# A change to a kernel

A Trainium2 kernel in Tile. Each change is traced through the code before it is run; then its result is given, and at the end why.

## The inputs

From the reference program:

~~~python
D_MODEL = 1024
BATCH = 1
SEQ = 256
DEPTH = 2
N_MIXERS = 4
GROUP_WIDTH = D_MODEL // N_MIXERS
HEADS = 4
HEAD_DIM = GROUP_WIDTH // HEADS
CONV_WIDTH = 3
SGU_CHUNK = 128
GLA_KEY_DIM = HEAD_DIM // 2
GLA_GATE_RANK = 16
GLA_GATE_NORMALIZER = 16.0
LA_CHUNK = 16
D_FF = 2816
N_EXPERTS = 8
TOP_K = 2
D_FF_EXPERT = 3584
N_MOD = 6
N_DENSE_LAYERS = (DEPTH + 1) // 2
N_MOE_LAYERS = DEPTH // 2
EPS = 1e-6
PROJ_SIZES = (
    GROUP_WIDTH, GROUP_WIDTH, GROUP_WIDTH,
    GROUP_WIDTH, GROUP_WIDTH,
    HEADS * GLA_KEY_DIM, HEADS * GLA_KEY_DIM, GROUP_WIDTH,
    GLA_GATE_RANK, GROUP_WIDTH,
    GROUP_WIDTH, GROUP_WIDTH, GROUP_WIDTH, GROUP_WIDTH,
)
IN_PROJ_WIDTH = sum(PROJ_SIZES)
N_HEADS = 16
HEAD_DIM_2 = D_MODEL // N_HEADS
HD = N_HEADS * HEAD_DIM_2
ROT_DIM = HEAD_DIM_2 // 4
ROPE_THETA = 500000.0
Q_BLOCK = 128
N_KV_GROUPS = 2
HEADS_PER_GROUP = N_HEADS // N_KV_GROUPS
CMP_LEN = 32
CMP_STRIDE = 16
CMP_HIDDEN = 256
SLC_LEN = 64
SLC_TOPK = 16
WIN = 512
def setup_inputs(seed=0):
    out = dict(first_inputs(seed))
    for name, value in second_inputs(seed + 1).items():
        if name != "x":
            out[name + "_2"] = value
    return out
def setup_inputs(seed=0):
    import zlib
    import numpy as np
    out = dict(_drawn_inputs(seed))
    spreads = {}
    factors = {'norm_ffn_g': 3.015,
     'sgu_norm_g': 8.0,
     'sgu_b': 8.0,
     'gla_b_gate': 5.515,
     'gla_norm_g': 7.513,
     'hgrn_lower_bounds': 3.35,
     'hgrn_norm_g': 8.0,
     'a_norm_2': 4.768,
     'a_b_f_2': 2.891,
     'a_q_gain_2': 8.0,
     'a_k_gain_2': 7.142,
     'kv_norm_2': 8.0,
     'kc_pe_2': 22.148,
     'vc_pe_2': 63.003,
     'kc_gain_2': 8.0,
     'ks_gain_2': 8.0,
     'kw_gain_2': 8.0,
     'b_norm_2': 8.0,
     'b_b_gate_2': 46.884,
     'b_q_gain_2': 8.0,
     'f_norm_2': 2.698,
     'f_conv_b_2': 5.654}
    for name, (base, spread) in spreads.items():
        noise = np.random.default_rng([zlib.crc32(name.encode()), seed]).standard_normal(out[name].shape)
        drawn = base * np.exp(spread * noise) if base else spread * noise
        out[name] = jnp.asarray(drawn.astype(out[name].dtype))
    for name, factor in factors.items():
        out[name] = (out[name] * factor).astype(out[name].dtype)
    return out
~~~

## The kernel

This version passes the check below. Parts that the changes do not touch are left out, as marked.

~~~python
from contextlib import ExitStack, contextmanager
import numpy as np
import concourse.bass as bass
import concourse.tile as tile
from concourse import mybir
from concourse._compat import with_exitstack
FT = mybir.dt.float32
FR = mybir.dt.float32r
BF = mybir.dt.bfloat16
I32 = mybir.dt.int32
U32 = mybir.dt.uint32
AF = mybir.ActivationFunctionType
OP = mybir.AluOpType
AX = mybir.AxisListType
P = 128
T = 256
D = 1024
NE = 8
# ... lines 19 to 26 left out
def _ts1024(w):
    return w.reshape(-1, 2, P, D).transpose(0, 2, 1, 3).reshape(-1, P, 2048)
def _kcol(w):
    return w.reshape(-1, P, w.shape[1]).transpose(1, 0, 2)
class Cols:
    def __init__(self):
        self.at, self.parts, self.n, self.early = {}, [], 0, 0
# ... lines 34 to 38 left out
        self.at[name] = (self.n, a.shape[1])
        self.n += a.shape[1]
        self.parts.append(a)
    def array(self):
        return np.ascontiguousarray(np.concatenate(self.parts, 1).astype(np.float32, copy=False))
# ... lines 44 to 110 left out
SHAPES = {n: np.zeros(s, np.float32) for n, s in dict(
    c=(1, D), norm_mix_g=(2, D), norm_ffn_g=(2, D), b_ada=(2, 6 * D), conv_w=(2, 3, 256), gla_b_gate=(2, P),
    gla_norm_g=(2, 64), hgrn_norm_g=(2, 64), hgrn_lower_bounds=(2, 256), gla_w_gate=(2, 16, P), f_conv_b_2=(2, 5632), f_conv_w_2=(2, 3, 5632),
    final_norm_g=(D,), a_norm_2=(1, D), a_q_gain_2=(1, 64), a_k_gain_2=(1, 64), kc_gain_2=(64,), ks_gain_2=(64,), kw_gain_2=(64,), b_q_gain_2=(1, 64),
# ... lines 115 to 118 left out
def pack(a):
    a = {k: np.asarray(v) for k, v in a.items()}
    o = {"x": a["x"].reshape(T, D), "w_ada": a["w_ada"]}
# ... lines 122 to 136 left out
    o["kvg"] = a["kv_norm_2"].reshape(1, D)
# ... lines 138 to 140 left out
    for n in ("1", "3"):
        w = a["moe_w" + n][0].reshape(NE, 2, 4, P, 7, 512).transpose(0, 4, 1, 3, 2, 5)
        o["moe" + n] = w.reshape(NE, 14, P, 2048)
    o["moe2"] = a["moe_w2"][0].reshape(NE, 14, 2, P, D).transpose(0, 1, 3, 2, 4).reshape(NE, 14, P, 2048)
# ... lines 145 to 148 left out
    w = a["kv_w_2"].reshape(D, 6, P)
    o["kv_w"] = np.concatenate([_ws(w[:, 0:2].reshape(D, 256)), _ws(w[:, [2, 4]].reshape(D, 256)),
                                _ts256(w[:, [3, 5]].reshape(D, 256))])
# ... lines 152 to 155 left out
    o["b_in"] = _ws(w[:, :D].reshape(D, 2, 8, 64).transpose(0, 2, 1, 3).reshape(D, D))
    o["b_g"] = _kcol(w[:, D:])
    o["b_out"] = _ts1024(a["b_w_out_2"][0].reshape(2, 8, 64, D).transpose(1, 0, 2, 3).reshape(D, D))
# ... lines 159 to 163 left out
class Stream:
# ... lines 165 to 170 left out
        self.held = 0
        self.across, self.AHEAD, self.pinned = False, -1, 0
        self.lent, self.other, self.until = [], [], 0
    def lend(self, tiles):
        self.lent += tiles
        self.load(self.held + self.RAW)
    def add(self, ap, halves=True):
        self.units.append((ap, halves))
    def load(self, upto):
        while self.loaded < len(self.units):
            if self.loaded < upto + len(self.other):
                t = [self.rawp.tile([P, 2048], FT, name="raw", tag="raw")]
# ... lines 183 to 192 left out
    def split_to(self, n, pool=False):
        n = min(n, self.SPLIT - self.pinned) - sum(self.across <= self.units[h // 2][1] for h in range(self.used, self.cut))
        while n > 0 and self.cut < 2 * len(self.units):
            u, h = divmod(self.cut, 2)
            if self.units[u][1]:
# ... lines 198 to 203 left out
                self.nc.scalar.copy(hi, src)
                (self.nc.gpsimd if pool else self.nc.vector).tensor_tensor(lo, src, hi.bitcast(FT), op=OP.subtract)
# ... lines 206 to 222 left out
        before, self.AHEAD = self.AHEAD, -1
# ... lines 224 to 243 left out
class Core:
    TAIL = 4
    FILL = [1, 1, 1, 1, 1, 1, 1, 2, 2, 2, 2, 1], [3], [1] * 17 + [0] * 5, [3], [1] + [0] * 11
    def __init__(self, ctx, tc, a, out, stop=None):
# ... lines 248 to 254 left out
        self.mine = self.part.enter_context(tc.tile_pool(name="first", bufs=1, side="right"))
        self.psum = pool("psum", bufs=8, space=bass.MemoryType.PSUM)
# ... lines 257 to 264 left out
    def row(self, ap):
        self.names += 1
        t = self.mine.tile([P, D], FT, name=f"row{self.names}", tag="row", bufs=3)
# ... lines 268 to 271 left out
        ps = self.ps("warm")
# ... lines 273 to 275 left out
    def spread(self, row, cols):
        for c in range(2):
# ... lines 278 to 281 left out
            self.nc.scalar.copy(row[:, c * 512:(c + 1) * 512], ps)
    def ps(self, name="ps"):
        self.names += 1
        return self.psum.tile([P, 512], FT, name=f"{name}{self.names}", tag="ps")
    def w(self, shape, name, dtype=FT, bufs=1):
        self.names += 1
        n = 4 * int(np.prod(shape[1:]))
        tag = next(t for t in self.classes if t >= n)
        if self.own and tag == 4096:
            return self.own.pool.tile(shape, dtype, name=f"{name}_{self.names}", tag="own", bufs=5)
        return self.work.tile(shape, dtype, name=f"{name}_{self.names}", tag=f"c{tag}", bufs=self.classes[tag])
# ... lines 293 to 304 left out
    def phase(self, name, side="left", **classes):
        self.shut()
        self.open = ExitStack()
        self.classes = {int(k[1:]): n for k, n in classes.items()}
        self.work = self.open.enter_context(self.tc.tile_pool(name=name, bufs=1, reuse_waits="tile", side=side))
# ... lines 310 to 327 left out
    def split_into(self, hi, lo, src, hi_eng="v"):
        if hi_eng == "v":
            self.nc.vector.tensor_copy(hi, src)
        else:
            self.nc.scalar.copy(hi, src)
        self.nc.vector.tensor_tensor(lo, src, hi.bitcast(FT), op=OP.subtract)
    def rms(self, out, ss, scale, bias):
# ... lines 335 to 337 left out
        a = self.nrm.tile([P, 3 * n], FT, name=f"rm{self.names}", tag="rs", bufs=4)
# ... lines 339 to 347 left out
    def rows(self):
        self.names += 1
        return (self.nrm.tile([P, 4], FT, name=f"st{self.names}", tag="st", bufs=4),
                self.nrm.tile([P, D], FT, name=f"xn{self.names}", tag="xn", bufs=2))
    def turn_rows(self, xn, c):
        ps = self.ps("tr").rearrange("p (k t) -> p k t", k=4)
# ... lines 354 to 356 left out
    def feat(self, tt, c, ps, gain, shift):
# ... lines 358 to 361 left out
        if shift is not None:
            self.names += 1
            tmp = self.nrm.tile([P, 4, P], FT, name=f"tf{self.names}", tag="tf", bufs=2)
# ... lines 365 to 370 left out
        late = c == 0 and shift is not None
        if not late:
            nc.scalar.copy(hi, tmp)
        sub = v if tt or shift is None else nc.gpsimd
        def rest():
            if late:
                v.tensor_copy(hi, tmp)
            sub.tensor_tensor(lo, tmp, hi.bitcast(FT), op=OP.subtract)
# ... lines 379 to 392 left out
    def summed(self, tt, row, n):
# ... lines 394 to 396 left out
        if n == 0:
            self.nc.vector.tensor_scalar(st[:, 2:3], st[:, 0:1], 1.0 / D, EPS, op0=OP.mult, op1=OP.add)
    def scaled(self, tt, row, then):
        st, xn = row
        self.rms(st[:, 3:4], st[:, 1:2], 1.0 / D, st[:, 2:3])
# ... lines 402 to 411 left out
        ps = [[self.turn_rows(xn, c) for c in range(2)] for _, xn in rows]
# ... lines 413 to 477 left out
        ps = self.ps("fu")
# ... lines 479 to 490 left out
        ps = [self.ps("tu"), self.ps("tu")]
# ... lines 492 to 500 left out
    def narrow(self, ap, n, queue=None):
        raw = self.w([P, 8, n], "nw", FT, 1)
# ... lines 503 to 507 left out
        ps = self.ps("nr")[:n, :T]
# ... lines 509 to 518 left out
    def setup(self):
        nc, a, keep = self.nc, self.a, self.keep
        self.kc, self.kv = constants(), vectors(SHAPES)
        self.x = keep.tile([P, 2, D], FT, name="x")
        self.consts = keep.tile([P, self.kc.n], FT, name="consts")
        self.vecs = keep.tile([P, self.kv.n], FT, name="vecs")
# ... lines 525 to 532 left out
        self.eps = keep.tile([P, 1], FT, name="eps")
        self.cT = self.mine.tile([P, 8], FT, name="cT")
# ... lines 535 to 538 left out
        self.modc = self.mine.tile([P, 2, 48], FT, name="modc")
        self.gs = self.mine.tile([P, 2, 2, 8], FT, name="gs")
# ... lines 541 to 545 left out
    def setup_late(self):
        nc = self.nc
        names = ["aqgain", "akgain", "kcgain", "ksgain", "kwgain", "bqgain"] + [n + l for n in ("glag", "hgg") for l in "01"]
        self.gains = self.keep.tile([P, len(names)], FT, name="gains")
# ... lines 550 to 557 left out
    def ada(self, l, g):
        nc = self.nc
        ps = self.ps("ada")
# ... lines 561 to 572 left out
        nc.scalar.copy(row, ps)
# ... lines 574 to 585 left out
        if g > 0:
            v = 2 if g == 1 else 5
            j0 = 0 if g == 1 else 2
            gate = self.row(self.a["rows_b"][l:l + 1, v * D:(v + 1) * D])
# ... lines 590 to 608 left out
    def lower_bounds(self):
        nc = self.nc
        t = self.w([P, 3, 2], "lb")
        self.lb = self.mine.tile([P, 2, 2], FT, name="lbs")
# ... lines 613 to 625 left out
    def linear(self, q, scale, masks, k, la, v, gain, gated, out):
# ... lines 627 to 654 left out
        ps = self.ps("lt")
# ... lines 656 to 659 left out
        nc.scalar.copy(kut.rearrange("p a f -> p (a f)"), ps[:, :2 * nt * P])
        ps = [self.ps("lsc") for _ in range(hg)]
# ... lines 662 to 683 left out
        ps = [self.ps("lkv") for _ in range(4)]
# ... lines 685 to 695 left out
        for i in range(nt):
            for r in range(4):
# ... lines 698 to 701 left out
                else:
                    nc.scalar.copy(o, s)
            self.names += 1
            d = self.mine.tile([P, 64, 16], FT, name=f"ldec{self.names}", tag="row", bufs=3)
            nc.scalar.copy(d, dec[:, None, i * 16:(i + 1) * 16].to_broadcast([P, 64, 16]))
# ... lines 707 to 733 left out
    def mixers(self, l, fill):
# ... lines 735 to 741 left out
        def tok(ps, tag):
            t = self.w([P, 2, 256], tag)
            for tt in range(2):
                nc.scalar.copy(t[:, tt], ps[tt][:, :256])
            return t
        def whole(ps, tag):
            t = self.w([P, 2, T], tag)
            nc.scalar.copy(t, ps)
# ... lines 750 to 764 left out
        ps = unit()
# ... lines 766 to 777 left out
        ps = self.ps("la")
# ... lines 779 to 791 left out
        ps = self.tok_unit()
# ... lines 793 to 806 left out
        ps = self.ps("sgm").rearrange("p (a t) -> p a t", a=2)
# ... lines 808 to 820 left out
        ps = unit()
        v.tensor_tensor(z, ps, z, op=OP.mult)
# ... lines 823 to 830 left out
        ps = unit()
        v.tensor_tensor(cv, ps, cv, op=OP.mult)
# ... lines 833 to 835 left out
    def mixer_weights(self, l, queue):
# ... lines 837 to 839 left out
        w = self.w([P, 4, P], "sguw", FT, 1)
        queue.dma_start(w, a["sgu_w"][l])
        g = self.w([P, 256], "sgug", FT, 1)
        queue.dma_start(g, a["sgu_g"][l:l + 1, :].partition_broadcast(P).rearrange("p a d -> p (a d)"))
        b = self.w([P, 2, P], "sgub", FT, 1)
# ... lines 845 to 918 left out
    def routing(self, l, n):
        nc = self.nc
        gain, shift = self.gs[:, l, n], self.modc[:, l, 24 * n:24 * n + 8]
        rows = []
        for cols, name in ((gain, "gr"), (shift, "sr")):
            rows.append(self.w([P, D], name))
            self.spread(rows[-1], cols)
        bias, weight = self.w([P, 8], "rb"), self.w([P, 8, 8], "rw")
        ps = self.ps("rb")[:, :8]
        for k in range(8):
            nc.tensor.matmul(ps, shift[:, k:k + 1].to_broadcast([P, P]), self.router[:, k], start=k == 0, stop=k == 7)
        nc.scalar.copy(bias, ps)
        nc.gpsimd.tensor_tensor(weight, self.router, gain[:, :, None].to_broadcast([P, 8, 8]), op=OP.mult)
        return rows, weight, bias
    def close_routed(self, acc, items, gate, mod, _):
        nc, v = self.nc, self.nc.vector
        m = nc.tensor.matmul
        (gain, shift), weight, bias = mod
        rows = [self.rows() for _ in range(2)]
        hs = [[t.rearrange("p a b -> p (a b)")[:, tt * D:(tt + 1) * D] for tt in range(2)] for t in self.hT]
        junk, lg = self.ps("sq"), self.ps("lg")
        logits, idx = self.w([P, 2, 8], "logit"), self.w([P, 2, 8], "idx", U32)
        self.routes = self.keep.tile([P, 64], FT, name="routes")
        self.top, self.rank = (self.routes[:, i:i + 16].rearrange("p (t e) -> p t e", t=2) for i in (0, 16))
        self.hot = self.routes[:, 32:].rearrange("p (t i e) -> p t i e", t=2, i=2)
        self.sel = self.keep.tile([P, 2, 8], BF, name="sel")
        def turn(tt, n):
            ps = self.turn_rows(self.x[:, tt], n)
            t = self.nrm.tile([P, 4, P], FT, name=f"xt{tt}{n}", tag="tf", bufs=2)
            nc.scalar.copy(t, ps)
            yield
            for k in range(4):
                m(lg[:, 8 * tt:8 * tt + 8], t[:, k], weight[:, 4 * n + k], start=n + k == 0, stop=n + k == 4)
            yield
        def top(tt):
            v.scalar_tensor_tensor(logits[:, tt], lg[:, 8 * tt:8 * tt + 8], rows[tt][0][:, 3:4], bias, op0=OP.mult, op1=OP.add)
            v.max(self.top[:, tt], logits[:, tt])
            v.max_index(idx[:, tt], self.top[:, tt], logits[:, tt])
        def split(tt, n):
            s = slice(n * 512, (n + 1) * 512)
            self.split_into(hs[0][tt][:, s], hs[1][tt][:, s], rows[tt][1][:, s], "s")
        def scaled(tt):
            st, xn = rows[tt]
            self.rms(st[:, 3:4], st[:, 1:2], 1.0 / D, st[:, 2:3])
            for n in range(2):
                s = slice(n * 512, (n + 1) * 512)
                v.scalar_tensor_tensor(xn[:, s], xn[:, s], st[:, 3:4], shift[:, s], op0=OP.mult, op1=OP.add)
        turns = [turn(tt, n) for tt in range(2) for n in range(2)]
        for tt in range(2):
            st, xn = rows[tt]
            for n in range(2):
                s = slice(n * 512, (n + 1) * 512)
                for i, (g, half, first, last) in enumerate(items):
                    at = 2 * tt + n
                    if at > 1 and i == 1:
                        next(turns[at - 2])
                    if at and i == 3:
                        next(turns[at - 1])
                    self.down_half(acc, g, half, first, last, tt, n)
                if at == 3:
                    top(0)
                self.residual(acc, gate, tt, n, xn, v)
                nc.scalar.activation(junk, self.x[:, tt, s], AF.Square, accum_out=st[:, n:n + 1])
                if n == 0:
                    v.tensor_scalar(st[:, 2:3], st[:, 0:1], 1.0 / D, EPS, op0=OP.mult, op1=OP.add)
                nc.gpsimd.tensor_tensor(xn[:, s], self.x[:, tt, s], gain[:, s], op=OP.mult)
                if tt and n == 0:
                    split(0, 0)
                    split(0, 1)
            if tt == 0:
                scaled(0)
        self.late = [self.row(None) for _ in range(2)]
        for _ in turns[2]:
            pass
        self.warm(4)
        next(turns[3])
        self.warm(4)
        next(turns[3])
        self.warm(9)
        scaled(1)
        self.s.ahead(1, True)
        top(1)
# ... lines 1001 to 1009 stand in the diff
        m(ps[:, 8:16], self.placeb, self.sel[:, 1], start=False, stop=True)
        self.warm(4)
        split(1, 0)
        v.tensor_copy(self.rank, ps[:, :16].rearrange("p (a e) -> p a e", a=2))
        pl = self.places(self.ranks(0) + self.ranks(1))
        split(1, 1)
        return hs, pl
    def weights(self):
        nc, v = self.nc, self.nc.vector
        m = nc.tensor.matmul
        top, hot = self.top, self.hot.rearrange("p t i e -> p (t i) e")
        tw = self.w([P, 2, 4], "tw")
        v.tensor_tensor(tw[:, :, 0:2], top[:, :, 0:2], top[:, :, 0:1].to_broadcast([P, 2, 2]), op=OP.subtract)
        nc.scalar.activation(tw[:, :, 0:2], tw[:, :, 0:2], AF.Exp)
        v.tensor_tensor(tw[:, :, 2:3], tw[:, :, 0:1], tw[:, :, 1:2], op=OP.add)
        v.reciprocal(tw[:, :, 3:4], tw[:, :, 2:3])
        v.tensor_tensor(tw[:, :, 0:2], tw[:, :, 0:2], tw[:, :, 3:4].to_broadcast([P, 2, 2]), op=OP.mult)
        self.comb = self.w([P, 2, 8], "comb")
        for tt in range(2):
            v.tensor_scalar(self.comb[:, tt], hot[:, 2 * tt], tw[:, tt, 0:1], None, op0=OP.mult)
            v.scalar_tensor_tensor(self.comb[:, tt], hot[:, 2 * tt + 1], tw[:, tt, 1:2], self.comb[:, tt],
                                   op0=OP.mult, op1=OP.add)
        ps = self.ps("all")
        for tt in range(2):
            m(ps[:, 0:8], self.oneb.to_broadcast([P, P]), self.sel[:, tt], start=tt == 0, stop=tt == 1)
        most = self.w([P, 1], "most")
        self.most = self.w([P, 1], "mosti", I32)
        v.tensor_reduce(most, ps[:, 0:8], axis=AX.X, op=OP.max)
        v.tensor_copy(self.most, most)
    def ranks(self, e):
        return [self.rank[:, tt, e:e + 1] for tt in range(2)]
    def places(self, rank, base=0.0):
        n = len(rank) // 2
        pl = self.w([P, 2, n, P], "pl", FR)
        for i, r in enumerate(rank):
            self.nc.vector.tensor_scalar(pl[:, i % 2, i // 2], self.cc("iota"), base - 1024, r, op0=OP.add, op1=OP.is_equal)
        return pl
    def turn_places(self, pl, i=0):
        pt = self.aside([P, T], "pt", FR, "tf")
        ps = self.ps("plt")
        for tt in range(2):
            self.nc.tensor.transpose(ps[:, tt * P:(tt + 1) * P], pl[:, tt, i].bitcast(FT), self.cc("ident"))
        self.nc.scalar.copy(pt, ps[:, :T])
        return pt
    def gather(self, pl, h):
        nc = self.nc
        n = pl.shape[2]
        out = [(self.w([P, 8, P], "xh", FR), self.w([P, 8, P], "xl", FR)) for _ in range(n)]
        for c in range(0, 8, 4 // n):
            ps = self.ps("ga").rearrange("p (k e t) -> p k e t", e=n, t=P)
            for k in range(4 // n):
                f = slice((c + k) * P, (c + k + 1) * P)
                for i in range(4):
                    tt, part = divmod(i, 2)
                    nc.tensor.matmul(ps[:, k], h[part][tt][:, f], pl[:, tt], start=i == 0, stop=i == 3)
            for e, (hi, lo) in enumerate(out):
                s = slice(c, c + 4 // n)
                self.split_into(hi[:, s], lo[:, s], ps[:, :, e], "s")
            yield out
    def chunk_mm(self, xg, half):
        ps = self.ps("h")
        for q in range(4):
            wh, wl = (t.rearrange("p (k c) -> p k c", k=2) for t in half())
            for k in range(2):
                j = 2 * q + k
                self.mm3(ps, (xg[0][:, j], xg[1][:, j]), (wh[:, k], wl[:, k]), j == 0, j == 7)
        return ps
    def chunk_gate(self, a, b):
        s = self.aside([P, 512], "es", FT, "xn")
        self.nc.scalar.activation(s, a, AF.Silu)
        self.nc.vector.tensor_tensor(s, b, s, op=OP.mult)
        return s
    def chunk_turn(self, s):
        ps = self.ps("et")
        for k in range(4):
            self.nc.tensor.transpose(ps[:, k * P:(k + 1) * P], s[:, k * P:(k + 1) * P], self.cc("ident"))
        hi, lo = self.w([P, 4, P], "egh", FR), self.w([P, 4, P], "egl", FR)
        f = lambda t: t.rearrange("p k t -> p (k t)")
        self.split_into(f(hi), f(lo), ps, "s")
        return hi, lo
    def chunk_down(self, y, g, half, first, last):
        for k in range(4):
            wh, wl = half()
            for n in range(2):
                self.chunk_step(y, g, (wh, wl), n, k, first, last)
    def chunk_step(self, y, g, w, n, k, first, last):
        s = slice(n * 512, (n + 1) * 512)
        self.mm3(y[n], (g[0][:, k], g[1][:, k]), (w[0][:, s], w[1][:, s]), first and k == 0, last and k == 3)
    def scatter(self, y, pt, comb):
        nc, v = self.nc, self.nc.vector
        hi, lo = self.w([P, D], "yh", FR), self.w([P, D], "yl", FR)
        def split(*halves):
            parts = [slice(n * 512, (n + 1) * 512) for n in halves]
            for n, s in zip(halves, parts):
                v.tensor_tensor(y[n], y[n], self.gate[1, 2][:, s], op=OP.mult)
            for n, s in zip(halves, parts):
                nc.scalar.copy(hi[:, s], y[n])
            for n, s in zip(halves, parts):
                v.tensor_tensor(lo[:, s], y[n], hi[:, s].bitcast(FT), op=OP.subtract)
        def move(tt, n):
            s = slice(n * 512, (n + 1) * 512)
            ps = self.ps("sc")
            for i, t in enumerate((hi, lo)):
                nc.tensor.matmul(ps, pt[:, tt * P:(tt + 1) * P], t[:, s], start=i == 0, stop=i == 1)
            x = self.x[:, tt, s]
            v.scalar_tensor_tensor(x, ps, comb[tt], x, op0=OP.mult, op1=OP.add)
        return split, move
    def experts(self, hs, pl, late, done):
        nc = self.nc
        comb = lambda e: [self.comb[:, tt, e:e + 1] for tt in range(2)]
        half = self.s.half
        self.s.ahead(2)
        *_, xgs = self.gather(pl, hs)
        pt = None
        prev = y = nxt = None
        moves = []
        def finish():
            nonlocal y, moves
            e, c, g, p = prev
            if c == 0:
                y = [self.ps("y"), self.ps("y")]
            self.chunk_down(y, g, half, c == 0, c == 6)
            if c == 6:
                split, move = self.scatter(y, p, comb(e))
                split(0, 1)
                moves = [(move, tt, n) for tt in range(2) for n in range(2)]
        for e in range(NE):
# ... lines 1137 to 1142 stand in the diff
                if pt is None:
                    pt = self.turn_places(pl)
                    self.weights()
                if prev:
                    prev = (prev[0], prev[1], self.chunk_turn(prev[2]), prev[3])
                b = self.chunk_mm(xg, half)
                s = self.chunk_gate(a, b)
                if prev:
                    finish()
                if e < NE - 1 and e % 2:
                    if c == 2:
                        npl = self.places(self.ranks(e + 1) + self.ranks(e + 2))
                    if c == 3:
                        nxt = self.gather(npl, hs)
                    if c > 2:
                        ready = next(nxt)
# ... lines 1159 to 1166 stand in the diff
                pt = npt
                if e % 2:
                    xgs, pl = ready, npl
        g = self.chunk_turn(prev[2])
        self.exp_ln()
        w = self.s.halves(4)
        split, move = self.scatter(y, pt, comb(NE - 1))
        for k in range(4):
            self.chunk_step(y, g, w[k], 0, k, False, True)
        split(0)
        for k in range(4):
            self.chunk_step(y, g, w[k], 1, k, False, True)
            if k == 2:
                move(0, 0)
                self.s.ahead(1, True)
        split(1)
        first, second = done
        first(0, 0, nc.vector)
        move(0, 1)
        first(0, 1, nc.gpsimd)
        for n in range(2):
            move(1, n)
        second()
    def over(self, hs):
        assert not self.s.other
        n = self.nc.values_load(self.most[0:1, 0:1], min_val=0, max_val=T)
        self.more.close()
        self.own = self.stack("over")
        with self.tc.If(n > P):
            with self.tc.For_i(0, NE, 1) as expert:
                self.overflow(expert, hs)
        self.own.close()
        self.own = None
    def overflow(self, e, hs):
        nc = self.nc
        rc = self.w([P, 2, 2], "rc")
        for i, t in enumerate((self.rank, self.comb)):
            for tt in range(2):
                nc.vector.tensor_copy(rc[:, i, tt:tt + 1], t[:, tt, bass.ds(e, 1)])
        col = lambda i: [rc[:, i, tt:tt + 1] for tt in range(2)]
        def halves(name, c):
            for i in range(4):
                raw = self.w([P, D], "oraw")
                nc.sync.dma_start(raw, self.a[name][bass.ds(e, 1), 2 * c + i // 2, :, i % 2 * D:(i % 2 + 1) * D]
                                  .rearrange("o p f -> (o p) f"))
                yield self.split_of(raw, [P, D], "os", "s")
        pl = self.places(col(0), float(P))
        *_, (xg,) = self.gather(pl, hs)
        pt = self.turn_places(pl)
        y = [self.ps("y"), self.ps("y")]
        for c in range(7):
            a = self.chunk_mm(xg, halves("moe1", c).__next__)
            b = self.chunk_mm(xg, halves("moe3", c).__next__)
            self.chunk_down(y, self.chunk_turn(self.chunk_gate(a, b)), halves("moe2", c).__next__, c == 0, c == 6)
        split, move = self.scatter(y, pt, col(1))
        split(0, 1)
        for tt in range(2):
            for n in range(2):
                move(tt, n)
    def exp_ln(self):
        self.nc.scalar.preload_act_table_set("natural_log_exp_and_others")
    def inv_rms(self, y, ms):
        self.inv_newton(y, ms, self.inv_guess(y, ms))
    def inv_guess(self, y, ms):
        nc = self.nc
        t = self.w(list(y.shape), "ir")
        nc.scalar.activation(y, ms, AF.Ln, bias=self.eps)
        nc.scalar.activation(y, y, AF.Exp, scale=-0.5)
        nc.scalar.activation(t, y, AF.Square)
        return t
    def inv_newton(self, y, ms, t):
        v = self.nc.vector
        v.scalar_tensor_tensor(t, ms, EPS, t, op0=OP.add, op1=OP.mult)
        v.scalar_tensor_tensor(y, t, 3.0, y, op0=OP.subtract, op1=OP.mult)
    def mean_norm(self, ps, gain, n=2 * T):
        g = self.mean_norm_in_two(ps, gain, n)
        next(g)
        return next(g)
    def mean_norm_in_two(self, ps, gain, n=2 * T):
        g = self.mean_norm_steps(ps, gain, n)
# ... lines 1247 to 1250 left out
    def mean_norm_steps(self, ps, gain, n=2 * T):
# ... lines 1252 to 1254 left out
        nc.scalar.copy(o, ps[:, :n])
# ... lines 1256 to 1267 left out
    def combined(self, fg, ag):
# ... lines 1269 to 1286 left out
        def norm(tt):
            st, xn = rows[tt]
            self.names += 1
            e = self.nrm.tile([P, 4], FT, name=f"st{self.names}", tag="st", bufs=4)
            v.tensor_tensor(st[:, 0:1], st[:, 0:1], st[:, 1:2], op=OP.add)
            v.tensor_scalar(e[:, 0:1], st[:, 2:3], 1.0 / D, EPS * EPS, op0=OP.mult, op1=OP.add)
            v.scalar_tensor_tensor(e[:, 1:2], st[:, 0:1], EPS / D, e[:, 0:1], op0=OP.mult, op1=OP.add)
            self.rms(e[:, 2:3], st[:, 3:4], 1.0 / D, e[:, 1:2])
# ... lines 1295 to 1298 left out
        def second():
# ... lines 1300 to 1308 left out
            late = norm(1)
            next(late)
            rest = self.turned(0, rows[0][1], then)
            rest[0]()
            next(late, None)
# ... lines 1314 to 1318 left out
        def last(tt):
            st = rows[tt][0]
            self.rms(st[:, 1:2], st[:, 0:1], 1.0 / D, self.eps)
            v.scalar_tensor_tensor(self.x[:, tt], self.x[:, tt], st[:, 1:2], fg, op0=OP.mult, op1=OP.mult)
        return (first, second), last
    def forgetting(self, last, next_norm):
# ... lines 1325 to 1328 left out
        vt = self.w([P, 2, D], "vt")
        def v_unit(u):
# ... lines 1331 to 1333 left out
            for tt in range(2):
                nc.scalar.copy(vt[:, tt, u * 256:(u + 1) * 256], ps[tt][:, :256])
# ... lines 1336 to 1359 left out
        nc.gpsimd.memset(cneg.bitcast(FT), 0.0)
# ... lines 1361 to 1367 left out
        v.scalar_tensor_tensor(cneg[32:48], x[32:48], -8.0, cneg[32:48].bitcast(FT), op0=OP.mult, op1=OP.subtract)
# ... lines 1369 to 1409 left out
        def turn(t):
            pt = []
            for hh in range(2):
# ... lines 1413 to 1416 left out
                nc.scalar.copy(o, ps[:, :3 * P]) if hh else v.tensor_copy(o, ps[:, :3 * P])
# ... lines 1418 to 1461 left out
    def angles(self):
# ... lines 1463 to 1470 left out
        self.cos = self.mine.tile([P, T], FT, name="cos")
        self.sin = self.mine.tile([P, T], FT, name="sin")
# ... lines 1473 to 1488 left out
        ps = self.ps("rp")
# ... lines 1490 to 1496 left out
    def compress(self, raw):
# ... lines 1498 to 1519 left out
        ps = self.ps("cmp")
# ... lines 1521 to 1530 left out
        nc.scalar.copy(x, ps[:64, :256])
# ... lines 1532 to 1539 left out
        ps = self.ps("cmt")
# ... lines 1541 to 1544 left out
        ps = self.ps("kc")
# ... lines 1546 to 1553 left out
        ps = self.ps("vc")
# ... lines 1555 to 1569 left out
    def sparse(self, rows, brow, hT, next_norm):
# ... lines 1571 to 1576 left out
        for tt in range(2):
            nc.scalar.copy(vt[:, tt].rearrange("p b g d -> p (b g d)"), self.first[tt][:, :256])
        ps = self.feat_unit()
        raw = self.w([P, 2, T], "raw")
        nc.scalar.copy(raw.rearrange("p a t -> p (a t)"), ps)
# ... lines 1582 to 1658 left out
        def compressed_turn(u):
# ... lines 1660 to 1664 left out
            nc.scalar.copy(o, ps[:, :T])
# ... lines 1666 to 1688 left out
        def turn(t, tt):
# ... lines 1690 to 1693 left out
            for h in range(1 + tt):
# ... lines 1695 to 1698 left out
                v.tensor_copy(o[:, c], ps) if h else nc.scalar.copy(o[:, c], ps)
# ... lines 1700 to 1753 left out
        more = [[] for _ in range(20)]
        for i, u in ((0, 1), (1, 1), (2, 1), *((2 + j, 2) for j in range(5)), *((6 + j, 3) for j in range(5))):
            more[i].append((query, u))
        for i in range(3):
            more[i].append((keys,))
# ... lines 1759 to 1768 left out
        for i, tt, k in ((11, 0, 0), (11, 0, 1), (12, 0, 2), (13, 0, 3), (15, 1, 0), (15, 1, 1), (16, 1, 2), (17, 1, 3)):
            more[i].append((downs, tt, k))
        for i, u in ((3, 0), (4, 1), (7, 2), (11, 3)):
            for j, f in enumerate((compressed, compressed_shares, compressed_turn)):
                more[i + j].append((f, u))
        seq = [(t, tt) for t in range(8) for tt in range(2)]
        for i in range(len(seq) + 3):
# ... lines 1776 to 1783 left out
            for f, *u in more[i]:
# ... lines 1785 to 1798 left out
    def plan(self):
# ... lines 1800 to 1817 left out
        for l in range(2):
# ... lines 1819 to 1827 left out
            else:
                for st in range(NE * 7 + 1):
                    if st < NE * 7:
                        e, c = divmod(st, 7)
                        units += [(a[n][e, 2 * c + i], True) for n in ("moe1", "moe3") for i in range(2)]
                    if st:
                        e, c = divmod(st - 1, 7)
                        units += [(a["moe2"][e, 2 * c + i], True) for i in range(2)]
                        if st == 7 * (NE - 1):
# ... lines 1837 to 1854 left out
    def run(self):
# ... lines 1856 to 1859 left out
        mixing = dict(c64=4, c256=2, c1024=6, c2048=13, c4096=5, c8192=2)
        self.phase("mix0", **mixing)
# ... lines 1862 to 1878 left out
        many = (n for part in self.FILL for n in part)
# ... lines 1880 to 1882 left out
        for l in range(2):
# ... lines 1884 to 1895 left out
            if l == 0:
                self.phase("ffn0", c64=8, c2048=20, c4096=4)
# ... lines 1898 to 1901 left out
                self.phase("mix1", **mixing)
                self.small = self.mixer_weights(1, nc.scalar)
                next(self.small)
                self.router = self.keep.tile([P, 8, 8], FT, name="router")
                nc.scalar.dma_start(self.router, a["router"])
        first = self.late
# ... lines 1908 to 1911 left out
        self.phase("fox", c64=8, c1024=4, c1536=8, c2048=11, c8192=3)
# ... lines 1913 to 1917 left out
        self.mine = self.part.enter_context(tc.tile_pool(name="second", bufs=1, side="right"))
# ... lines 1919 to 1921 left out
        ffn = dict(c64=8, c1024=4, c2048=20)
        self.phase("cff0", **ffn)
# ... lines 1924 to 1926 left out
        self.phase("nsa", c64=12, c256=2, c512=6, c1024=7, c1536=3, c2048=12, c4096=3)
# ... lines 1928 to 1931 left out
        self.phase("cff1", **ffn)
# ... lines 1933 to 1937 left out
def body(ctx, tc, a, out, stop=None):
    ctx.enter_context(tc.manual_schedule())
    Core(ctx, tc, a, out, stop).run()
def kernel(**inputs):
# ... lines 1942 to 1947 left out
    out = nc.dram_tensor("out_0_dram", (T, D), FT, kind="ExternalOutput").ap()
# ... lines 1949 to 1951 left out
    return r.results[0]["out_0_dram"].reshape(1, T, D)
~~~

## The check

Each version is built for the chip and then run in the instruction-level simulator with its race detector on. The run must end, and the outputs must be finite and agree with the reference within bounds. A version can fail by a data race, a semaphore race, a deadlock, NaN or inf, wrong values, a read of memory that it has not written, or a refusal by the build. The simulator fills memory that was never written with NaN and refuses most reads of bytes that still belong to an earlier tile. Tile gives a tile its slot at its first write; tiles of one tag take their slots in the order in which the code first writes them, while other ready work may be reordered; a deadlock over slots is found when the kernel is built.

## Change 1, to the kernel above

~~~diff
--- before.py
+++ after.py
@@ -1001,9 +1001,9 @@
         v.tensor_tensor(self.hot, self.cc("iota")[:, None, None, :8].to_broadcast([P, 2, 2, 8]),
                         idx[:, :, 0:2, None].to_broadcast([P, 2, 2, 8]), op=OP.is_equal)
         v.tensor_tensor(self.sel, self.hot[:, :, 0], self.hot[:, :, 1], op=OP.add)
-        self.phase("moe", "right", c64=10, c256=1, c1024=2, c2048=5, c4096=6)
+        self.phase("moe", "right", c64=10, c256=1, c1024=4, c2048=7, c4096=6)
         self.more = self.stack("more")
-        self.s.lend([[self.more.pool.tile([P, 2048], FT, name=f"more{i}")] for i in range(4)] + [self.late])
+        self.s.lend([[self.more.pool.tile([P, 2048], FT, name=f"more{i}")] for i in range(3)] + [self.late])
         ps = self.ps("rank")
         m(ps[:, 0:8], self.placeb, self.sel[:, 0], start=True, stop=True)
         m(ps[:, 8:16], self.oneb.to_broadcast([P, P]), self.sel[:, 0], start=True, stop=False)
@@ -1137,6 +1137,8 @@
             xg = xgs[e % 2]
             for c in range(7):
                 a = self.chunk_mm(xg, half)
+                if e == NE - 1 and c == 1:
+                    self.over(hs)
                 for move, *m in moves:
                     move(*m)
                 moves = []
@@ -1159,8 +1161,6 @@
                 if e < NE - 1 and c == 4:
                     npt = self.turn_places(npl if e % 2 else pl, 1 - e % 2)
                 prev = (e, c, s, pt)
-                if e == NE - 1 and c == 0:
-                    self.over(hs)
                 if e == NE - 1 and c == 4:
                     late()
             if e < NE - 1:
~~~

### Trace

1. The hunks, in order.
- Hunk 1a: the "moe" work pool grows, `c1024` from 2 to 4 slots and `c2048` from 5 to 7.
- Hunk 1b: the `more` tiles lent to the weight stream drop from 4 to 3, each `[P, 2048]` FT.
- Hunk 2: `self.over(hs)` is now traced at e=7, c=1, right after `a = self.chunk_mm(xg, half)`. This touches PSUM tag "ps", work tags `c64`, `c1024`, `c2048`, the `own` pool and `self.x`.
- Hunk 3: the old call at e=7, c=0, after `prev = (e, c, s, pt)`, is removed.

2. SBUF space. `w` picks the tag from `n = 4 * prod(shape[1:])`, bytes per partition. The work pool gains 2×1024 + 2×2048 = 6144 bytes and `more` loses 8192, so the total falls by 2048 while `more` is open. `over` closes `more` and opens `own` with `bufs=5` of 4096 = 20480 bytes, inside the 24576 released. The sum in that state also stays 2048 below the old peak.

3. `assert not self.s.other`. The lent tiles must be out of the stream before `self.more.close()`. The lines that empty `other` and set `until` are left out. The printed plan has a hook at `if st == 7 * (NE - 1)`, st=49, after the `moe2` units of (e=6, c=6). `finish()` at e=7, c=0 consumes those units, ahead of both the old and the new call, so the new call lies further past the hook.

4. Stale reads. `self.most`, `self.rank` and `self.comb` are written in `close_routed` and in `weights()` at e=0, c=0. `overflow` adds into `self.x` through `move`, as do the main moves. Expert 6's moves run at c=1 or earlier (step 5) and all of them are additions on VectorE to the same tile, so the order alters only rounding.

5. When does expert 6 finish? At e=7, c=0, `prev` is (6, 6). `finish()` runs `chunk_down` with `last` true, then `scatter`, `split(0, 1)`, and sets `moves` to four entries. These run at the next trip, e=7, c=1, in `for move, *m in moves`, which now stands after `self.over(hs)`. At the old place the same four moves were also pending, so `yh`, `yl` (`c4096`) and expert 6's `pt` cross the block in both versions.

6. What crosses the block that did not before? Only what is traced between the two places: `chunk_mm` at c=1. It makes `ps = self.ps("h")`, writes it by `mm3`, and returns it as `a`. Its reader is `nc.scalar.activation(s, a, AF.Silu)` in `chunk_gate(a, b)`, traced after the `If`. So one "ps" slot is held for the whole block.

7. PSUM held by the outer code. The pool is `pool("psum", bufs=8, space=PSUM)`, with `[P, 512]` FT tiles of 2 KiB; the Trainium skill, "PSUM — Partial Sum Buffer", gives 8 banks of 2 KiB. Expert 6's `y[0]`, `y[1]` are last read in `split(0, 1)` before the block. Expert 7's `y` is allocated by `finish()` when `prev` has c=0, at trip c=1, after the block. The c=0 `a` and `b` are read by `chunk_gate` at c=0. Held: 1 bank, leaving 7.

8. PSUM demand inside `overflow`. `gather` with n=1 takes "ga" twice (c=0, 4), each freed by `split_into`. "plt" is freed by `scalar.copy(pt, ...)`. In the loop `y` holds 2 from its first write at c=0. `a` and `b` hold 2 until `chunk_gate`, then "et" takes 1, and "sc" takes 1 at a time after `split`. The peak that must coexist is 4 or 5 of 7. Could a slot order force a wait on the held bank? `y` itself stays live over 7 trips of three allocations, 21 against 8 slots, so slots come from those that are free.

9. SBUF tags inside the block. `c2048`: `egh`, `egl` at 2048 bytes; expert 6's pair is last read in `chunk_down` at c=0, and `chunk_turn(prev[2])` for c=0 comes after the block. Seven slots exceed the pair needed. `c1024`: `pl` at n=1 is 1024 bytes, one of four. Tag "tf": the `pt` tiles of experts 6 and 7 are pending; `aside` is left out, and the move adds no holder.

10. Weight stream. `overflow` loads through its own `halves`, not `self.s.half`. The main order of `half()` calls is unchanged; four more halves are consumed before the block.

11. Weighing. The riskiest new access is `a` ("h") living in PSUM across the `If` and `For_i`, read afterwards by the Silu. `bufs=8` against a peak of 1 + 5 closes the slot count, and no accumulation group is open, since `j == 7` ends `a` before the block. The open risks are in unseen lines: the stream's handling of 3 lent tiles and the assert. No printed line shows a fault, so a pass is expected.

Verdict before the run: it passes the check (chance of passing: 77 in 100).

### Result

The version deadlocked.

~~~text
DeadlockException: Deadlock detected!
Tile ga773_13010 (needed by I-12987, BassTileConditionalBlock from kernel.py::1195) is waiting for a slot of tag 'ps' of pool 'psum' (bufs=8); only 1 of that tag's slots is held (by h768_12924), but this control-flow block can't start until as many are free as its body uses.
If the tiles on a line above must be live at the same time, raise bufs= for their tag or give some of them another tag.
  line 1949, in kernel: with tile.TileContext(nc) as tc:
~~~

## Why change 1 failed

Another version passed the same check. Against the failing version:

~~~diff
--- before.py
+++ after.py
@@ -1001,9 +1001,9 @@
         v.tensor_tensor(self.hot, self.cc("iota")[:, None, None, :8].to_broadcast([P, 2, 2, 8]),
                         idx[:, :, 0:2, None].to_broadcast([P, 2, 2, 8]), op=OP.is_equal)
         v.tensor_tensor(self.sel, self.hot[:, :, 0], self.hot[:, :, 1], op=OP.add)
-        self.phase("moe", "right", c64=10, c256=1, c1024=4, c2048=7, c4096=6)
+        self.phase("moe", "right", c64=10, c256=1, c1024=2, c2048=5, c4096=6)
         self.more = self.stack("more")
-        self.s.lend([[self.more.pool.tile([P, 2048], FT, name=f"more{i}")] for i in range(3)] + [self.late])
+        self.s.lend([[self.more.pool.tile([P, 2048], FT, name=f"more{i}")] for i in range(4)] + [self.late])
         ps = self.ps("rank")
         m(ps[:, 0:8], self.placeb, self.sel[:, 0], start=True, stop=True)
         m(ps[:, 8:16], self.oneb.to_broadcast([P, P]), self.sel[:, 0], start=True, stop=False)
@@ -1130,6 +1130,12 @@
                 y = [self.ps("y"), self.ps("y")]
             self.chunk_down(y, g, half, c == 0, c == 6)
             if c == 6:
+                if e == NE - 2:
+                    t = self.w([P, D], "yt")
+                    nc.scalar.copy(t[:, :512], y[0])
+                    nc.vector.tensor_copy(t[:, 512:], y[1])
+                    y = [t[:, :512], t[:, 512:]]
+                    self.over(hs)
                 split, move = self.scatter(y, p, comb(e))
                 split(0, 1)
                 moves = [(move, tt, n) for tt in range(2) for n in range(2)]
@@ -1137,8 +1143,6 @@
             xg = xgs[e % 2]
             for c in range(7):
                 a = self.chunk_mm(xg, half)
-                if e == NE - 1 and c == 1:
-                    self.over(hs)
                 for move, *m in moves:
                     move(*m)
                 moves = []
~~~

The rule comes from the message: a control-flow block cannot start until as many slots of a tag are free as its body uses. The body of `with self.tc.If(n > P)` makes 30 "ps" tiles in `overflow` ("ga" 2, "plt" 1, "y" 2, 7×3 in the loop, "sc" 4) against `bufs=8`. It blocks with only one slot held, so it needs all 8.

The change traces `self.over(hs)` right after `a = self.chunk_mm(xg, half)` at e=7, c=1. That tile, `h768_12924`, is released only after `chunk_gate(a, b)`, which comes after the block. The block waits for the slot for `ga773_13010`; the slot waits for the block.

At the old place no "ps" tile was live: `chunk_gate` and `split(0, 1)` had already read `a`, `b` and `y`.

The repair removes that call and puts it in `finish()` for `e == NE - 2`, after `chunk_gate`. It first copies `y[0]`, `y[1]` into the SBUF tile `yt`, so no PSUM tile crosses the block. This cures the cycle; the pool sizes and the fourth `more` tile that it also restores are SBUF and hold no "ps" slot.

On a chip. The build stops while the instructions are being ordered, so no program exists and nothing reaches a chip.

The trace in hindsight. Step 6 found the right tile: "So one "ps" slot is held for the whole block." Step 8 then went wrong: "The peak that must coexist is 4 or 5 of 7", and step 11 closed with "a peak of 1 + 5". It was assumed without checking that tiles inside an `If` draw free slots one at a time, as in straight code. The message shows the block waits at entry for all the slots its body uses.

The printed code gave the warning. The body makes 30 "ps" tiles for 8 slots, the passing call stood where step 7's own count gives 0 banks held, and `over` opens a separate `own` pool for the block's 4096-byte tiles.

Step 9 used the same peak reasoning for `c2048`, so that closure does not follow either; the message names only "ps", and the passing versions also hold the c=0 `s` across the block. Its `c1024` closure stands, since the whole body makes two such tiles, `pl` and `pt`, for four slots. Step 2's first sums stand, but its last does not: with `own` open the total is 6144 + 20480 = 26624 bytes against the old 32768 of `more`, so 6144 below the old peak and not 2048; the space still suffices.

To carry over. When a call that opens `tc.If` moves, list per tag the tiles written before the block and read after it, and compare the free slots with the slots the whole body uses, not with its peak of live tiles. Under `tc.manual_schedule()`, as here, if the body makes at least `bufs` tiles of a tag, expect one tile of that tag that the body does not use, held for a reader after the block, to deadlock the build.
